# A change to a kernel

A Trainium2 kernel in raw Bass. Each change is traced through the code before it is run; then its result is given, and at the end why.

## The inputs

From the reference program:

~~~python
D_MODEL = 1024
BATCH = 1
SEQ = 1024
DEPTH = 2
CHUNK = 64
HEAD_DIM = 64
A_Q_HEADS = 8
A_KV_HEADS = 2
A_WINDOW = 128
A_WINDOW_CHUNKS = A_WINDOW // CHUNK
B_HEADS = 8
SB_BLOCK = 128
C_HEADS = 16
C_LEFT_CHUNKS = 8
C_REL_CLIP = 256
C_REL_SIZE = (CHUNK - 1) + C_REL_CLIP + 1
T5_BUCKETS = 32
T5_MAX_DIST = 128
N_GROUPS = 4
EXPERTS_PER_GROUP = 8
N_EXPERTS = N_GROUPS * EXPERTS_PER_GROUP
D_EXPERT = 512
MOE_TOP_K = 2
MOE_BLOCK = 128
DEEPNORM_ALPHA = (2 * DEPTH) ** 0.25
DEEPNORM_BETA = (8 * DEPTH) ** -0.25
LN_EPS = 1e-5
NEG_INF = -1e30
N_EVEN = (DEPTH + 1) // 2
N_ODD = DEPTH // 2
A_Q_W = A_Q_HEADS * HEAD_DIM
A_KV_W = A_KV_HEADS * HEAD_DIM
B_W = B_HEADS * HEAD_DIM
AB_SPLIT_SIZES = (A_Q_W, A_KV_W, A_KV_W, B_W, B_W, B_W)
AB_IN = sum(AB_SPLIT_SIZES)
AB_OUT = A_Q_W + B_W
C_W = C_HEADS * HEAD_DIM
kernel_name = "hybrid_swa_stickbreak_chunkattn_hmoe"
_drawn_inputs = setup_inputs
def setup_inputs(seed: int = 0) -> dict:
    key = jax.random.key(seed)
    ks = jax.random.split(key, 18)
    f32 = jnp.float32
    nrm = lambda k, shape, sc: jax.random.normal(k, shape, f32) * sc
    return {
        "x": nrm(ks[0], (BATCH, SEQ, D_MODEL), 1.0),
        "ab_w_in": nrm(ks[1], (N_EVEN, D_MODEL, AB_IN), D_MODEL ** -0.5),
        "ab_w_out": nrm(ks[2], (N_EVEN, AB_OUT, D_MODEL), AB_OUT ** -0.5 * DEEPNORM_BETA),
        "ab_sinks": nrm(ks[3], (N_EVEN, A_Q_HEADS), 0.5),
        "t5_bias": nrm(ks[4], (T5_BUCKETS, A_Q_HEADS), 0.5),
        "c_w_in": nrm(ks[5], (N_ODD, D_MODEL, 3 * C_W), D_MODEL ** -0.5),
        "c_w_out": nrm(ks[6], (N_ODD, C_W, D_MODEL), C_W ** -0.5 * DEEPNORM_BETA),
        "c_rel_bias": nrm(ks[7], (N_ODD, C_HEADS, C_REL_SIZE), 0.5),
        "ln_gain": 1.0 + nrm(ks[8], (DEPTH, 2, D_MODEL), 0.02),
        "ln_bias": nrm(ks[9], (DEPTH, 2, D_MODEL), 0.02),
        "moe_w_group": nrm(ks[10], (DEPTH, D_MODEL, N_GROUPS), D_MODEL ** -0.5),
        "moe_b_group": nrm(ks[11], (DEPTH, N_GROUPS), 0.01),
        "moe_w_router": nrm(ks[12], (DEPTH, N_GROUPS, D_MODEL, EXPERTS_PER_GROUP), D_MODEL ** -0.5),
        "moe_b_router": nrm(ks[13], (DEPTH, N_GROUPS, EXPERTS_PER_GROUP), 0.01),
        "moe_w_gate": nrm(ks[14], (DEPTH, N_EXPERTS, D_MODEL, D_EXPERT), D_MODEL ** -0.5),
        "moe_w_up": nrm(ks[15], (DEPTH, N_EXPERTS, D_MODEL, D_EXPERT), D_MODEL ** -0.5),
        "moe_w_down": nrm(ks[16], (DEPTH, N_EXPERTS, D_EXPERT, D_MODEL), D_EXPERT ** -0.5 * DEEPNORM_BETA),
    }
def setup_inputs(seed=0):
    import zlib
    import numpy as np
    out = dict(_drawn_inputs(seed))
    spreads = {}
    factors = {'ab_sinks': 25.416,
     'c_rel_bias': 2.957,
     'moe_b_group': 17.033,
     'moe_b_router': 7.258,
     't5_bias': 2.956}
    for name, (base, spread) in spreads.items():
        noise = np.random.default_rng([zlib.crc32(name.encode()), seed]).standard_normal(out[name].shape)
        drawn = base * np.exp(spread * noise) if base else spread * noise
        out[name] = jnp.asarray(drawn.astype(out[name].dtype))
    for name, factor in factors.items():
        out[name] = (out[name] * factor).astype(out[name].dtype)
    return out
~~~

## The kernel

This version passes the check below. Parts that the changes do not touch are left out, as marked.

~~~python
import math
from contextlib import ExitStack
import numpy as np
import concourse.bass as bass
import concourse.mybir as mybir
F32 = mybir.dt.float32
F32R = mybir.dt.float32r
BF16 = mybir.dt.bfloat16
I32 = mybir.dt.int32
ALU = mybir.AluOpType
ACT = mybir.ActivationFunctionType
AX = mybir.AxisListType
P = 128
SEQ = 1024
D = 1024
TILES = SEQ // P
CH = D // P
DH = 64
BANK = 512
CHUNK = 64
ALPHA = 4 ** 0.25
LN_EPS = 1e-5
NEG = -1e30
# ... lines 24 to 32 left out
SLOT_W = 4096
KB = 256
AT_X_HI, AT_X_LO, AT_ROWS, AT_WORK = 0, 32, 64, 96
AT_GATE = 185
AT_ROUTE, AT_CHOICE, AT_PICKS = 172.25, 201, 168.25
EARLY, MADE = 2, 1
# ... lines 39 to 56 left out
class Job:
    def __init__(self, m, pair):
        self.m, self.pair = m, pair
        p = pair.p
        if pair.kind == "a":
            self.cols = {Q: [(p * DH, DH, 0), (p * DH + 256, DH, DH)], K: [(512, P, 0)], V: [(640, P, 0)]}[m]
        else:
            base = {"b": {Q: 768, K: 1280, V: 1792}, "c": {Q: 0, K: 1024, V: 2048}}[pair.kind][m]
            self.cols = [(base + p * P, P, 0)]
class Layer:
    def __init__(self, pairs, first, fills):
# ... lines 68 to 87 left out
        for i, j in enumerate(self.jobs):
            so_far[self.slot[i]] += 16 * len(j.cols)
# ... lines 90 to 137 left out
class Chain:
    def __init__(self, eng, sem, base=0):
        self.eng, self.sem, self.base, self.n = eng, sem, base, 0
    def link(self, ins):
        self.n += 1
        ins.then_inc(self.sem, 1)
        self.eng.wait_ge(self.sem, self.base + self.n)
def build(nc, x, ab_w_in, ab_w_out, ab_sinks, t5_bias, c_w_in, c_w_out, c_rel_bias, ln_gain, ln_bias,
          moe_w_group, moe_b_group, moe_w_router, moe_b_router, moe_w_gate, moe_w_up, moe_w_down, out):
    ctx = ExitStack()
    with ctx:
# ... lines 149 to 159 left out
        ident = sb("ident", [P, P])
# ... lines 161 to 166 left out
        w_pair = sb("w_pair", [P, 2, TILES])
# ... lines 168 to 180 left out
        def place(kb, elements, dt=F32):
            names[0] += 1
            assert kb * 1024 + elements * (2 if dt == BF16 else 4) <= ARENA_KB * 1024
            return nc.alloc_sbuf_tensor_at(f"arena_{names[0]}", [P, elements], dt, offset=arena0 + int(kb * 1024))[:]
        class Pen:
            def __init__(self, kb):
                self.kb = kb
            def __call__(self, elements, dt=F32):
                a = place(self.kb, elements, dt)
                self.kb += (elements + 7) // 8 * 8 / KB
                return a
        x_hi = place(AT_X_HI, CH * SEQ, F32R).rearrange("p (c t) -> p c t", c=CH)
        x_lo = place(AT_X_LO, CH * SEQ, F32R).rearrange("p (c t) -> p c t", c=CH)
        rows_all = place(AT_ROWS, TILES * D).rearrange("p (t d) -> p t d", t=TILES)
        line_c = place(AT_WORK + 52, LINE_C)
        line_a = place(AT_WORK + 56, LINE_A)
        phase_sems = []
        def sems(*names):
            made = [nc.alloc_semaphore(n) for n in names]
# ... lines 200 to 215 left out
        w_raw = [place(AT_WORK + 4 * m, CH * P) for m in range(3)]
# ... lines 217 to 221 left out
        def fetch_job(eng, layer, i):
            slot = LAYERS[layer].slot[i]
            for c0, w, at in LAYERS[layer].jobs[i].cols:
# ... lines 225 to 227 left out
        first_w_hi = [place(AT_WORK + 89 + 8 * i, CH * P, F32R) for i in range(2)]
        first_w_lo = [place(AT_WORK + 93 + 8 * i, CH * P, F32R) for i in range(2)]
        first_raw = [place(kb, CH * P) for kb in (AT_WORK + 93, AT_WORK + 101, 8)]
        def raw_of(layer, i):
            return first_raw[i] if layer == 1 and i < 3 else w_raw[LAYERS[layer].slot[i]]
        y_chunks = [place(AT_ROWS + 4 * n, SEQ) for n in range(CH)]
        def y_of(layer, n):
            return w_raw[0] if layer == 0 and n == CH - 1 else y_chunks[n]
        out_slots = [place(AT_WORK + 89 + 4 * i, D) for i in range(4)] + w_raw[1:3]
# ... lines 237 to 247 left out
        def transpose_group(pe, dst_bank, rows, c0, n, stride):
            for j in range(n):
                m = pe.transpose(dst_bank[:, j * P:(j + 1) * P], rows[:, c0 + j:rows.shape[1]:stride], ident[:])
# ... lines 251 to 261 left out
        scaled, made_half, made, x1_late, early_hi = lasting_sems("scaled", "made_half", "made", "x1_late", "early_hi")
        class Load:
            def __init__(self):
# ... lines 265 to 286 left out
                def gpsimd(pool):
                    chain = Chain(pool, ident_ready)
                    chain.link(pool.memset(ident[:], 0.0))
                    chain.link(pool.affine_select(out=ident[:], in_=ident[:], compare_op=ALU.not_equal, fill=1.0,
# ... lines 291 to 381 left out
        def attention(layer, lead):
# ... lines 383 to 389 left out
            w_hi = first_w_hi + [place(WK + 32, CH * P, F32R)]
            w_lo = first_w_lo + [place(WK + 40, CH * P, F32R)]
# ... lines 392 to 398 left out
            small = place(WK + 105, 64)
            v_t = place(WK + 4, SEQ)
            if has_b:
# ... lines 402 to 404 left out
                left.append([pen(SEQ), place(AT_ROWS + 28, SEQ)])
                floor = place(WK + 8, SEQ)
# ... lines 407 to 438 left out
            B_TURN, B_PROJ, B_OUT = 4, 6, 7
# ... lines 440 to 489 left out
            def _(pe):
# ... lines 491 to 525 left out
                def turn(s, h, what):
# ... lines 527 to 531 left out
                    for b in range(4 * g, min(pair.blocks[t], 4 * g + 4)):
                        mm = pe.transpose(bank(B_TURN + h)[:, (b - 4 * g) * P:(b - 4 * g + 1) * P],
                                          probs_of(s, h)[:, b * P:(b + 1) * P], ident[:])
                    mm.then_inc(t_ready[h], 1)
                def turn_values(s, h):
# ... lines 537 to 539 left out
                    for j in range(4):
                        mm = pe.transpose(bank(B_TURN + h)[:, j * P:(j + 1) * P],
                                          v_t[:, (4 * h + j) * P:(4 * h + j + 1) * P], ident[:])
# ... lines 543 to 601 left out
            def _(act):
# ... lines 603 to 607 left out
                def keep_half(i, g):
                    job = plan.jobs[i]
                    b, kv = job.pair.n % 2, job.pair.kv
                    cols = half_cols(g)
# ... lines 612 to 614 left out
                    if job.m == Q:
                        act.mul(q_hi[b][:, cols], job_bank(i, g), DH ** -0.5).then_inc(hi_kept, 1)
                    elif job.m == K:
                        act.copy(k_hi[kv][:, cols], job_bank(i, g)).then_inc(hi_kept, 1)
# ... lines 619 to 626 left out
                def soft(s, h):
# ... lines 628 to 632 left out
                    act.activation(probs_a[s % 2][h][:, 0:ahead + nk], biased[h][:, 0:ahead + nk], ACT.Exp,
                                   bias=low[s % 2][h], scale=-1.0, accum_out=rowsum[s % 2][h]
                                   ).then_inc(e_ready[h], 1)
                def sigmoid(s, h):
# ... lines 637 to 642 left out
                    act.activation(keep[h][:, 0:pair.blocks[t] * P], score_cols(pair, t, h), ACT.Sigmoid, scale=-1.0
# ... lines 644 to 651 left out
                act.activation(small[:, 12:13], ident[:, 0:1], ACT.Exp)
# ... lines 653 to 673 left out
            def _(dve):
# ... lines 675 to 678 left out
                def keep_half(i, g):
                    job = plan.jobs[i]
                    b, kv = job.pair.n % 2, job.pair.kv
                    cols = half_cols(g)
# ... lines 683 to 686 left out
                    if job.m == Q:
                        dve.scalar_tensor_tensor(out=q_lo[b][:, cols], in0=job_bank(i, g), scalar=DH ** -0.5,
                                                 in1=q_hi[b][:, cols].bitcast(F32), op0=ALU.mult, op1=ALU.subtract
                                                 ).then_inc(proj_kept, 1)
                    elif job.m == K:
                        split_lo(dve, k_lo[kv][:, cols], job_bank(i, g), k_hi[kv][:, cols]).then_inc(proj_kept, 1)
                    else:
# ... lines 694 to 697 left out
                        if job.pair.soft:
                            dve.tensor_copy(v_t[:, cols], job_bank(i, g)).then_inc(proj_kept, 1)
# ... lines 700 to 711 left out
                def lower(s, h):
# ... lines 713 to 721 left out
                    dve.tensor_tensor_reduce(out=biased[h][:, ahead:ahead + nk], in0=score_cols(pair, t, h),
                                             in1=bias[pair.n % 2][h][:, 0:nk][:, ::-1], scale=-1.0, scalar=3.0e38,
# ... lines 724 to 729 left out
                def scale(s):
                    pair, t = plan.at(s)
                    for h in range(2):
                        dve.wait_ge(e_ready[h], s + 1)
                        ins = dve.reciprocal(recip[s % 2][h], rowsum[s % 2][h])
                    chain.link(ins)
                    for h in range(2):
                        mine = probs_of(s, h)[:, 0:pair.blocks[t] * P]
                        dve.tensor_scalar(mine, mine, recip[s % 2][h], None, ALU.mult).then_inc(p_ready[h], 1)
# ... lines 739 to 751 left out
                def keep_y(s):
# ... lines 753 to 757 left out
                    else:
                        for i in range(4):
                            a = t - 3 + i
                            ins = dve.tensor_scalar(y[:, a * P:(a + 1) * P], bank(B_OUT)[:, i * P:(i + 1) * P],
                                                    last_values[b_of(pair)][:, a:a + 1], None, ALU.add)
                        ins.then_inc(y_kept, 1)
# ... lines 764 to 776 left out
                if plan.at(0)[0].soft:
                    scale(0)
                split_w(plan.first + 1)
                for s in range(plan.steps):
# ... lines 781 to 785 left out
                    if s + 1 < plan.steps and plan.at(s + 1)[0].soft:
                        scale(s + 1)
# ... lines 788 to 796 left out
            def _(pool):
                lead.gpsimd(pool)
                chain = Chain(pool, pool_seq)
                for n in range(n_soft):
                    pool.wait_ge(bias_in[n % 2], 32 * (n // 2 + 1))
                    first = CHUNK if n_a else 0
                    for h in range(2):
# ... lines 804 to 806 left out
                        ins = pool.memset(bias[n % 2][h][CHUNK:P, width - first - CHUNK:width], NEG)
                    ins.then_inc(bias_ready, 1)
# ... lines 809 to 831 left out
        def norm_apply(act, rows, t, nth, scale_ready, normed):
            st = stats[:, t % 4, :]
            act.wait_ge(scale_ready, nth + 1)
            act.activation(rows, rows, ACT.Identity, bias=st[:, 17:18], scale=st[:, 16:17]).then_inc(normed, 1)
# ... lines 836 to 842 left out
        class MixerOut:
            def __init__(self, layer, moe):
                self.layer, self.moe = layer, moe
                n = f"_m{layer}"
                w_hi = place(AT_W_HI, CH * D, F32R).rearrange("p (c n) -> p c n", c=CH)
                w_lo = place(AT_W_LO, CH * D, F32R).rearrange("p (c n) -> p c n", c=CH)
                x_t = place(AT_WORK, D)
                gain_bias = place(AT_WORK + 4, 2 * D).rearrange("p (k n) -> p k n", k=2)
# ... lines 851 to 863 left out
                T, G, E = TILES, GROUPS, EXPERTS
# ... lines 865 to 883 left out
                one = place(AT_CHOICE, ENTRIES * E, BF16).rearrange("p (f e) -> p f e", f=ENTRIES)
                rank = place(AT_CHOICE + 1, ENTRIES)
                count_row = place(AT_CHOICE + 1.25, E)
# ... lines 887 to 890 left out
                ended = place(44, EXTRA * E).rearrange("p (j e) -> p j e", j=EXTRA)
# ... lines 892 to 899 left out
                def sync(sp):
# ... lines 901 to 913 left out
                    for cols, src in ((gain_cols, ln_gain), (bias_cols, ln_bias)):
                        sp.dma_start(cols, src[layer, 0:1, :].rearrange("o (p c) -> (o p) c", c=CH)
# ... lines 916 to 936 left out
                def keep_at_work(pe, b, n):
                    for _ in range(n):
                        pe.matmul(bank(b)[:, 0:P], ident[:], ident[:], start=True, stop=True)
                def tensor(pe):
# ... lines 941 to 959 left out
                    def ranks(g):
# ... lines 961 to 963 left out
                        for i, t in enumerate(ROUTE_GROUPS[g]):
                            cols = rank_bank(g)[:, i * E:(i + 1) * E]
                            mm = pe.matmul(cols, before_bf[:], chosen[:, t, :], start=True, stop=(t == 0))
                            if t > 0:
                                mm = pe.matmul(cols, ones_bf[:], so_far[:, t, :], start=False, stop=True)
# ... lines 969 to 1074 left out
                def vector(dve):
# ... lines 1076 to 1102 left out
                    def scale_route():
                        dve.wait_ge(par_in, 16 * N_PAR)
                        def wide(cols):
                            return cols.unsqueeze(2).to_broadcast([P, CH, G + E])
# ... lines 1107 to 1125 left out
                    def choose(g, parts=(0, 1)):
# ... lines 1127 to 1144 left out
                        if 0 in parts:
# ... lines 1146 to 1152 left out
                            for i in range(nt):
                                ins = dve.tensor_tensor(se[:, i, :].rearrange("p (g e) -> p g e", g=G),
# ... lines 1155 to 1157 left out
                            L(ins)
# ... lines 1159 to 1172 left out
                        ins = dve.tensor_tensor(chosen[:, ts, :], ones[0], ones[1], ALU.add)
                        for t in group[:-1]:
                            L(ins)
                            ins = dve.tensor_tensor(so_far[:, t + 1, :], so_far[:, t, :], chosen[:, t, :], ALU.add)
                        ins.then_inc(chosen_sent, 1)
                        dve.wait_ge(chosen_sent, g + 1)
                        t = group[-1]
                        ins = dve.tensor_tensor(so_far[:, t + 1, :], so_far[:, t, :], chosen[:, t, :], ALU.add)
                        if g == len(ROUTE_GROUPS) - 1:
                            ins.then_inc(chosen_sent, 1)
                        else:
                            L(ins)
# ... lines 1185 to 1244 left out
                def pair_weights(dve):
# ... lines 1246 to 1252 left out
                    L(dve.tensor_tensor(w_pair[:, 0, :], gate, near, ALU.mult))
                    dve.tensor_tensor(w_pair[:, 1, :], w_pair[:, 0, :], gap, ALU.mult).then_inc(weighed, 1)
# ... lines 1255 to 1314 left out
        ln_pars = place(176, 2 * D).rearrange("p (k n) -> p k n", k=2)
        ln_in = lasting_sems("ln_in")[0]
        class Moe:
            def __init__(self, layer):
# ... lines 1319 to 1328 left out
                self.raw = [place(AT_GATE, SLOT_W), place(0, SLOT_W), place(16, SLOT_W)]
                self.w_hi = [place(32 + 16 * w, SLOT_W, F32R) for w in range(3)]
                self.w_lo = [place(112 - 16 * w, SLOT_W, F32R) for w in range(3)]
                self.x_raw = [place(112 - 16 * w, SLOT_W) for w in range(3)]
# ... lines 1333 to 1337 left out
            def half_of(self, e, w, s):
                cols = slice(s * SLOT_W // 2, (s + 1) * SLOT_W // 2)
                return cols, self.src[w][bass.ds(e, 1), :, cols].rearrange("o p n -> (o p) n")
            def fetch_half(self, sp, e, w, s):
                cols, src = self.half_of(e, w, s)
                sp.dma_start(self.raw[w][:, cols], src).then_inc(self.raw_in[w][s], 16)
# ... lines 1344 to 1346 left out
            def run(self, before, combine):
# ... lines 1348 to 1354 left out
                (rows_in0, rows_in1, y_out0, y_out1, x_rows_in, x_out, cleared, w_sent, picked, tail_hi, tail_lo) = sems(
                    *[s + n for s in ("rows_in0", "rows_in1", "y_out0", "y_out1", "x_rows", "x_out", "cleared",
                                      "w_sent", "picked", "tail_hi", "tail_lo")])
# ... lines 1358 to 1379 left out
                picks, tail = combine.picks, (combine.tail_hi, combine.tail_lo)
                HALF = SLOT_W // 2
# ... lines 1382 to 1432 left out
                def _(sp):
# ... lines 1434 to 1451 left out
                    combine.weights_ahead(sp)
                    sp.wait_ge(lo_ready[UP], 1 + 2 * EXPERTS)
                    sp.wait_ge(gate_done, 1 + EXPERTS)
                    combine.rows_ahead(sp, 0)
# ... lines 1456 to 1458 left out
                    combine.fetch_rows(sp, 0)
                    sp.wait_ge(up_done, 1 + EXPERTS - 1)
                    combine.fetch_rows(sp, 1)
                    sp.wait_ge(up_done, 1 + EXPERTS)
                    combine.fetch_rows(sp, 2)
                    for t in range(3, TILES - 1):
                        combine.fetch_rows(sp, t)
# ... lines 1466 to 1468 left out
                    def first():
                        sp.wait_ge(before.lists_ready, EXTRAS)
                        for t in range(TILES - 1):
                            combine.rows_here(sp, t)
                        combine.x1_here(sp, 0)
                        combine.early_done(sp)
                    def more(j):
# ... lines 1476 to 1478 left out
                        for w in range(3):
                            for s in range(2):
                                cols, src = self.half_of(e, w, s)
                                sp.dma_start(self.x_raw[w][:, cols], src).then_inc(x_raw, 16)
                    def after():
                        sp.wait_ge(cleared, 3)
                        for t in range(TILES - 1):
                            combine.fetch_rows(sp, t, w_sent)
                        for t in range(3):
                            combine.fetch_x1(sp, t, w_sent)
                    extra_blocks(sp, count, first, more, after)
                @block.gpsimd
                def _(pool):
# ... lines 1492 to 1513 left out
                    def clear_rows():
                        for b in range(2):
                            ins = pool.memset(rows[b], 0.0)
                        ins.then_inc(rows_ready, 1)
# ... lines 1518 to 1545 left out
                    def first():
                        pool.wait_ge(before.lists_ready, EXTRAS)
                        combine.early_done(pool)
# ... lines 1549 to 1565 left out
                def _(pe):
# ... lines 1567 to 1587 left out
                    def step(e, i, b, last):
                        if not last:
# ... lines 1590 to 1599 left out
                        if last:
# ... lines 1601 to 1608 left out
                        mm_down(pe, down_hi, lambda: pe.wait_ge(lo_ready[DOWN], 1 + 2 * (e + 1)),
                                down_done if last else None).then_inc(down_done, 1)
# ... lines 1611 to 1629 left out
                        pe.wait_ge(x_y, 1 + j)
                        mm_down(pe, lambda: None, lambda: None).then_inc(x_down, 1)
                    for _ in range(FILL):
                        pe.matmul(bank(B_GATE[0]), picks[:, 0:P], picks[:, 0:BANK], start=True, stop=True)
                    pe.wait_ge(tail_lo, 2)
                    extra_blocks(pe, count, first, more, lambda: None)
                @block.scalar
                def _(act):
                    def split_half(w, e, s):
                        act.wait_ge(self.raw_in[w][s], 1 + 16 * (e + 1))
                        cols = slice(s * HALF, (s + 1) * HALF)
                        act.copy(w_hi[w][:, cols], self.raw[w][:, cols]).then_inc(hi_ready[w], 1)
                    def split(w, e):
                        act.wait_ge(used[w], 1 + e)
                        for s in range(2):
                            split_half(w, e, s)
                    before.scalar(act, lambda s: split_half(GATE, 0, s))
                    split(UP, 0)
                    act.wait_ge(before.x1_first, 16 * (TILES // 2))
                    split(DOWN, 0)
                    before.exponentials(act)
                    act.wait_ge(xt_ready, 1 + 1)
                    act.copy(c_hi[0], bank(B_XT, 2)).then_inc(xh_kept, 1)
                    act.wait_ge(xt_ready, 1 + 2)
                    act.copy(c_hi[1], bank(B_XT, 2)).then_inc(xh_kept, 1)
                    split(GATE, 1)
                    def step(e, i, b, last):
                        act.wait_ge(gate_done, 1 + e + 1)
                        act.wait_ge(h_ready, 1 + e)
                        act.activation(act_g, bank(B_GATE[b]), ACT.Silu).then_inc(act_ready, 1)
                        if e == 6:
                            act.wait_ge(before.weighed, WEIGHTS)
                            act.dma_start(w_dram.rearrange("(p n) o -> p (n o)", p=P),
                                          w_pair[:].rearrange("p k t -> p (k t)")).then_inc(w_sent, 16)
                        if e > 0 and not last:
                            act.wait_ge(up_done, 1 + e)
                            act.wait_ge(xt_ready, 1 + e + 2)
                            act.copy(c_hi[1 - b], bank(B_XT, 2)).then_inc(xh_kept, 1)
                        if e > 0:
                            split(DOWN, e)
                        if not last:
                            split(UP, e + 1)
                        act.wait_ge(ht_ready, 1 + e + 1)
                        act.wait_ge(down_done, 1 + e)
                        act.copy(h_hi, bank(B_HT)).then_inc(hh_kept, 1)
                        if has_gate(e + 2):
                            split(GATE, e + 2)
                        act.wait_ge(res_free, e + 1)
                        if not last:
                            act.wait_ge(down_done, 1 + e + 1)
                            act.copy(res[b][:, 0:BANK], bank(B_Y)).then_inc(y_act, 1)
                            return
# ... lines 1682 to 1687 stand in the diff
                        for s in range(2):
                            act.wait_ge(down_done, ALL_DOWN - 1 + s)
                            act.mul(tail[0][:, s * BANK:(s + 1) * BANK], bank(B_Y + s), w_slot).then_inc(tail_hi, 1)
                        if not combine.last:
                            combine.scale_rows(act, 0)
                        combine.scale_rows(act, 1)
                    each(step)
                    def more(j):
                        for w in range(3):
                            if w == 0:
                                act.wait_ge(x_raw, 1 + 96 * (j + 1))
                                act.wait_ge(x_down, 1 + j)
                            act.copy(w_hi[w], self.x_raw[w]).then_inc(x_hi_w, 1)
                        act.wait_ge(x_turn, 1 + j + 1)
                        act.copy(c_hi[0], bank(B_XT, 2)).then_inc(x_colh, 1)
                        act.wait_ge(x_up, 1 + j + 1)
                        act.activation(act_g, bank(B_GATE[0]), ACT.Silu).then_inc(x_act, 1)
                        act.wait_ge(x_ht, 1 + j + 1)
                        act.copy(h_hi, bank(B_HT)).then_inc(x_hth, 1)
                    count = extra_count(act)
                    def first():
                        act.wait_ge(before.lists_ready, EXTRAS)
                        combine.early_done(act)
# ... lines 1711 to 1717 stand in the diff
                def _(dve):
                    def split_half(w, e, s):
                        cols = slice(s * HALF, (s + 1) * HALF)
                        dve.wait_ge(hi_ready[w], 1 + 2 * e + s + 1)
                        split_lo(dve, w_lo[w][:, cols], self.raw[w][:, cols], w_hi[w][:, cols]
                                 ).then_inc(lo_ready[w], 1)
                    def split(w, e):
                        for s in range(2):
                            split_half(w, e, s)
                    def keep_cols(e, b):
                        dve.wait_ge(xh_kept, 1 + e + 1)
                        split_lo(dve, c_lo[b], bank(B_XT, 2), c_hi[b]).then_inc(xl_kept, 1)
                    chain, count = Chain(dve, picked), []
                    before.vector(dve)
                    split(GATE, 0)
                    split(UP, 0)
                    keep_cols(0, 0)
                    dve.wait_ge(before.x1_out, 16 * (TILES - TILES // 2))
                    split(DOWN, 0)
                    keep_cols(1, 1)
                    split(GATE, 1)
                    def step(e, i, b, last):
                        if last:
                            split_half(DOWN, e, 0)
                        elif e > 0:
                            keep_cols(e + 1, 1 - b)
                            split(DOWN, e)
                        dve.wait_ge(act_ready, 1 + e + 1)
                        dve.wait_ge(up_done, 1 + e + 1)
                        dve.wait_ge(ht_ready, 1 + e)
                        dve.tensor_tensor(hid, act_g, bank(B_UP), ALU.mult).then_inc(h_ready, 1)
                        if not last:
                            split_half(UP, e + 1, 0)
                        dve.wait_ge(hh_kept, 1 + e + 1)
                        split_lo(dve, h_lo, bank(B_HT), h_hi).then_inc(hl_kept, 1)
                        if not last:
                            split_half(UP, e + 1, 1)
                        if e == 4:
                            before.pair_weights(dve)
                        if e == 5:
                            place_weights()
                        if e == 6:
                            find_tokens()
                        if 8 <= e < 8 + TILES:
                            pick(e - 8)
                        if has_gate(e + 2):
                            split(GATE, e + 2)
                        elif not last:
                            dve.wait_ge(gate_done, 1 + EXPERTS)
                            before.plan_extras(dve)
                        else:
                            split_half(DOWN, e, 1)
                            count.append(extra_count(dve))
                            combine.split_early(dve, 0)
                            if combine.last:
                                combine.make(dve, 0)
                        if not last:
                            dve.wait_ge(down_done, 1 + e + 1)
                            dve.wait_ge(res_free, e + 1)
                            dve.tensor_copy(res[b][:, BANK:2 * BANK], bank(B_Y + 1)).then_inc(y_dve, 1)
                            return
                        dve.wait_ge(y_out[0], 8 * EXPERTS)
                        dve.wait_ge(x_rows_in, 16)
                        for s in range(2):
                            cols = slice(s * BANK, (s + 1) * BANK)
                            dve.wait_ge(tail_hi, s + 1)
                            dve.scalar_tensor_tensor(out=tail[1][:, cols], in0=bank(B_Y + s), scalar=w_slot,
                                                     in1=tail[0][:, cols].bitcast(F32), op0=ALU.mult,
                                                     op1=ALU.subtract).then_inc(tail_lo, 1)
                        if not combine.last:
                            combine.make(dve, 0)
                    def place_weights():
                        pairs = slot_rows[:, LAST, 1:2]
                        chain.link(dve.tensor_copy(last_pair, pairs))
                        chain.link(dve.tensor_scalar(pair_tile, pairs, 8, None, ALU.arith_shift_right))
                        chain.link(dve.tensor_copy(pair_tile_f, pair_tile))
                        chain.link(dve.tensor_scalar(last_pair, last_pair, float(TILES), None, ALU.mult))
                        chain.link(dve.scalar_tensor_tensor(out=last_pair, in0=pair_tile_f,
                                                            scalar=1.0 - 2 * P * TILES, in1=last_pair,
                                                            op0=ALU.mult, op1=ALU.add))
                        chain.link(dve.tensor_copy(w_place, last_pair))
                    def find_tokens():
                        chain.link(dve.tensor_copy(last_token, slot_rows[:, LAST, 0:1]))
                        chain.link(dve.tensor_scalar(token_in, tile_from[:], last_token, None, ALU.add))
                    def pick(t):
                        dve.tensor_scalar(picks[:, t * P:(t + 1) * P], iota_cols[:], token_in[:, t:t + 1], None,
                                          ALU.is_equal)
                    each(step)
                    def more(j):
                        for w in range(3):
                            dve.wait_ge(x_hi_w, 1 + 3 * j + w + 1)
                            ins = split_lo(dve, w_lo[w], self.x_raw[w], w_hi[w])
                        ins.then_inc(x_w, 1)
                        dve.wait_ge(x_colh, 1 + j + 1)
                        split_lo(dve, c_lo[0], bank(B_XT, 2), c_hi[0]).then_inc(x_cols, 1)
                        dve.wait_ge(x_act, 1 + j + 1)
                        dve.tensor_tensor(hid, act_g, bank(B_UP), ALU.mult).then_inc(x_h, 1)
                        dve.wait_ge(x_hth, 1 + j + 1)
                        split_lo(dve, h_lo, bank(B_HT), h_hi).then_inc(x_htl, 1)
                        dve.wait_ge(x_down, 1 + j + 1)
                        dve.tensor_copy(rows[0], bank(B_Y, 2)).then_inc(x_y, 1)
                    def first():
                        combine.rows_here(dve, 5)
                        combine.rows_here(dve, 6)
# ... lines 1822 to 1828 stand in the diff
            def __init__(self, layer):
                self.layer, self.last = layer, layer == 1
                self.firsts = [place(kb, D) for kb in (128, 136, 140, 112, 120, 96, 104, 160)]
# ... lines 1832 to 1838 stand in the diff
                self.picks = place(AT_PICKS, SEQ, F32R)
            def fetch_x1(self, sp, t, sem):
                sp.dma_start(self.x1[t], x1_dram[t * P:(t + 1) * P, :]).then_inc(sem, 16)
            def rows_ahead(self, sp, group):
                if group == 0 and not self.last:
                    fetch_job(sp, 1, 2)
                for t in range(4 * group, min(4 * group + 4, self.ahead)):
                    self.fetch_x1(sp, t, x1_in[group])
            def weights_ahead(self, sp):
                if not self.last:
                    for i in range(2):
                        fetch_job(sp, 1, i)
            def fetch_rows(self, sp, t, sem=None):
                both = o_dram[2 * t * P:2 * (t + 1) * P, :].rearrange("(p k) d -> p k d", k=2)
                sp.dma_start(self.firsts[t], both[:, 0, :]).then_inc(sem or rows_in[t], 16)
                sp.dma_start(self.seconds[t], both[:, 1, :]).then_inc(sem or rows_in[t], 16)
            def last_rows(self, sp):
                self.rows_ahead(sp, 1)
                self.fetch_rows(sp, TILES - 1)
                for t in range(self.ahead, TILES):
                    self.fetch_x1(sp, t, x1_late)
            def rows_here(self, eng, t):
                eng.wait_ge(rows_in[t], 16 + 32 * (self.layer + 1))
            def x1_here(self, eng, t):
                if t < self.ahead:
                    eng.wait_ge(x1_in[t // 4], 64 * (self.layer + 1 if t < 4 else 1))
                else:
                    eng.wait_ge(x1_late, 16 * (TILES - self.ahead))
            def split_early_hi(self, act, i):
                if not self.last:
                    act.wait_ge(raw_in[i], raw_before[1][i] + LAYERS[1].landed[i])
                    split_hi(act, first_w_hi[i], first_raw[i]).then_inc(early_hi, 1)
            def split_early(self, dve, i):
                if not self.last:
                    dve.wait_ge(early_hi, i + 1)
# ... lines 1874 to 1880 stand in the diff
                if t >= MADE:
                    ins = self.scale(act, self.seconds, 1, t)
                ins.then_inc(scaled, 1)
            def was_scaled(self, eng, t):
                eng.wait_ge(scaled, TILES * self.layer + t + 1)
            def was_made(self, eng, t):
                eng.wait_ge(made, MADE * self.layer + t + 1)
            def early_done(self, eng):
                self.was_scaled(eng, EARLY - 1)
                self.was_made(eng, MADE - 1)
            def weigh_second(self, dve, t):
                return dve.scalar_tensor_tensor(out=self.firsts[t], in0=self.seconds[t],
                                                scalar=w_pair[:, 1, t:t + 1], in1=self.firsts[t],
                                                op0=ALU.mult, op1=ALU.add)
            def add_x1(self, dve, t):
                return dve.scalar_tensor_tensor(out=self.firsts[t], in0=self.x1[t], scalar=ALPHA,
# ... lines 1897 to 1903 stand in the diff
                self.add_x1(dve, t).then_inc(made, 1)
            def make_again(self, dve, chain, t):
                chain.link(self.weigh_second(dve, t))
                chain.link(self.add_x1(dve, t))
            def begin(self):
                layer, last, rows = self.layer, self.last, self.rows
                firsts, seconds, x1 = self.firsts, self.seconds, self.x1
                n = f"_c{layer}"
                (summed, added, var_ready, root_ready, scale_ready, normed, gained, shifted, ended, turned,
                 hi_kept, lo_kept, out_done, chain_sem) = sems(*[s + n for s in (
                     "summed", "added", "var_ready", "root_ready", "scale_ready", "normed", "gained",
                     "shifted", "ended", "turned", "hi_kept", "lo_kept", "out_done", "chain")])
                dst = out[0] if last else x2_dram
                whole = (TILES - 2, TILES - 1) if last else ()
                shared = [t for t in range(TILES) if t not in whole]
                write_order = (0, 1, 2, 3, 4, 6, 5, 7) if last else range(TILES)
                def held(t):
                    return sum_banks(t) if t in whole else rows[t]
                def tile_ended(eng, t):
                    if t in whole:
                        eng.wait_ge(ended, whole.index(t) + 1)
                    else:
                        eng.wait_ge(shifted, shared.index(t) + 1)
                pairs_of_banks = 4 if last else 2
                def sum_banks(t):
                    return bank(2 * (t % 4), 2) if last else bank(2 + 2 * (t % 2), 2)
                def sync(sp):
                    self.last_rows(sp)
                    for t in write_order:
                        tile_ended(sp, t)
                        sp.dma_start(dst[t * P:(t + 1) * P, :], rows[t]).then_inc(out_done, 16)
                    sp.wait_ge(out_done, 16 * TILES)
                def gpsimd(pool):
                    pool.wait_ge(ln_in, 32 * (layer + 1))
                    for i, t in enumerate(shared):
                        norm_gain(pool, rows[t], ln_pars[:, 0, :], i, normed, gained)
                        norm_shift(pool, rows[t], ln_pars[:, 1, :], i, gained, shifted)
                def sum_up(pe, t):
                    if t >= pairs_of_banks:
                        pe.wait_ge(added, t - pairs_of_banks + 1)
# ... lines 1944 to 1958 stand in the diff
                def act_norm(act, t):
                    norm_root(act, t, var_ready, root_ready)
                    if t not in whole:
                        norm_apply(act, rows[t], t, shared.index(t), scale_ready, normed)
                def add(dve, chain, t):
                    dve.wait_ge(summed, t + 1)
                    if t in self.by_vector:
                        self.rows_here(dve, t)
                        chain.link(dve.scalar_tensor_tensor(out=sum_banks(t), in0=firsts[t],
                                                            scalar=w_pair[:, 0, t:t + 1], in1=sum_banks(t),
                                                            op0=ALU.mult, op1=ALU.add))
                    if t < MADE:
                        self.was_made(dve, t)
                        ins = dve.tensor_tensor(held(t), firsts[t], sum_banks(t), ALU.add)
                    else:
                        self.x1_here(dve, t)
                        ins = dve.scalar_tensor_tensor(out=held(t), in0=x1[t], scalar=ALPHA, in1=sum_banks(t),
                                                       op0=ALU.mult, op1=ALU.add)
                    ins.then_inc(added, 1)
                def moments(dve, chain, t):
                    dve.wait_ge(added, t + 1)
                    norm_begin(dve, held(t), t, chain, var_ready)
                def finish(dve, chain, t):
                    if t not in whole:
                        norm_scale(dve, t, chain, root_ready, scale_ready)
                        return
                    st = stats[:, t % 4, :]
                    dve.wait_ge(ln_in, 32 * (layer + 1))
                    chain.link(dve.scalar_tensor_tensor(out=held(t), in0=held(t), scalar=st[:, 12:13],
                                                        in1=ln_pars[:, 0, :], op0=ALU.subtract, op1=ALU.mult))
                    dve.wait_ge(root_ready, t + 1)
                    chain.link(dve.reciprocal(st[:, 16:17], st[:, 15:16]))
                    dve.scalar_tensor_tensor(out=rows[t], in0=held(t), scalar=st[:, 16:17],
                                             in1=ln_pars[:, 1, :], op0=ALU.mult, op1=ALU.add).then_inc(ended, 1)
                def scalar(act, split_w=None, keep_half=None, first_split=None):
                    def keep_tile(t):
                        if t == 0:
                            act.wait_ge(added, self.ahead)
                            first_split()
                        for g in (2 * t, 2 * t + 1):
                            act.wait_ge(turned, g + 1)
                            split_hi(act, cols_of(x_hi, g % 2, g // 2), by_chunk(g % 2)).then_inc(hi_kept, 1)
                    self.scale_rows(act, 2)
                    for t in range(TILES):
                        if t >= 1:
                            act_norm(act, t - 1)
                        if 1 <= t < TILES - 2:
                            self.scale_rows(act, t + 2)
                        if not last and t == 1:
                            act.wait_ge(added, 2)
                            split_w(2)
                        if t >= 3 and not last:
                            keep_tile(t - 3)
                    act_norm(act, TILES - 1)
                    if not last:
# ... lines 2014 to 2018 left out
                def vector(dve, split_w=None, keep_half=None):
# ... lines 2020 to 2026 left out
                    for t in range(TILES):
# ... lines 2028 to 2033 left out
                        if not last and t == 1:
                            split_w(2)
                        if t >= 3 and not last:
                            keep_tile(t - 3)
                    finish(dve, chain, TILES - 1)
                    if not last:
# ... lines 2040 to 2045 left out
                def tensor(pe, project=None):
                    for t in range(TILES if last else 4):
                        sum_up(pe, t)
                    if last:
# ... lines 2050 to 2101 left out
        for layer in range(2):
            phase(lambda: attention(layer, lead()))
            moe, combine = Moe(layer), Combine(layer)
            phase(lambda: moe.run(MixerOut(layer, moe), combine))
            lead = combine.begin
        phase(combine.run)
# ... lines 2108 to 2122 left out
~~~

## The check

Each version is built for the chip and then run in the instruction-level simulator with its race detector on. The run must end, and the outputs must be finite and agree with the reference within bounds. A version can fail by a data race, a semaphore race, a deadlock, NaN or inf, wrong values, a read of memory that it has not written, or a refusal by the build. The simulator fills memory that was never written with NaN and refuses most reads of bytes that still belong to an earlier tile.

## Change 1, to the kernel above

~~~diff
--- before.py
+++ after.py
@@ -1682,6 +1682,7 @@
                         act.wait_ge(lo_ready[GATE], 1 + 2 * EXPERTS)
                         for i in range(2):
                             combine.split_early_hi(act, i)
+                        combine.make_diags(act)
                         if combine.last:
                             combine.scale_rows(act, 0)
                         act.wait_ge(x_rows_in, 16)
@@ -1711,7 +1712,8 @@
                     def after():
                         act.wait_ge(w_sent, 16 + 32 * (TILES - 1) + 16 * 3)
                         combine.scale(act, combine.firsts, 0, 0).then_inc(tail_hi, 1)
-                        combine.scale(act, combine.seconds, 1, 1).then_inc(tail_hi, 1)
+                        if not combine.last:
+                            combine.scale(act, combine.seconds, 1, 1).then_inc(tail_hi, 1)
                     extra_blocks(act, count, first, more, after)
                     act.activation(stats[:, 0, 19:20], ident[:, 0:1], ACT.Sqrt)
                 @block.vector
@@ -1822,7 +1824,7 @@
                         before.mark_extras(dve)
                         before.keep_extras(dve)
                     def after():
-                        dve.wait_ge(tail_hi, 2 + EARLY)
+                        dve.wait_ge(tail_hi, 2 + combine.scaled_early)
                         combine.make_again(dve, chain, 0)
                     extra_blocks(dve, count[0], first, more, after)
         class Combine:
@@ -1832,7 +1834,9 @@
                 self.seconds = [place(kb, D) for kb in (132, 144, 148, 116, 124, 100, 108, 164)]
                 self.rows = [place(AT_ROWS + 4 * t, D) for t in range(TILES)]
                 self.ahead = TILES if self.last else TILES // 2
-                self.by_vector = (1, 3, 5, 7) if self.last else (1, 4, 5, 6, 7)
+                self.by_vector = () if self.last else (1, 4, 5, 6, 7)
+                self.scaled_early = EARLY - self.last
+                self.diags = [[place(AT_GATE + t + k / 2, P) for t in range(TILES)] for k in range(2)]
                 homes = (32, 36, 40, 12) + ((16, 20, 24, 28) if self.last else ())
                 self.x1 = [place(kb, D) for kb in homes] + self.rows[self.ahead:]
                 self.tail_hi, self.tail_lo = place(156, D, F32R), place(152, D, F32R)
@@ -1874,7 +1878,15 @@
                     split_lo(dve, first_w_lo[i], first_raw[i], first_w_hi[i])
             def scale(self, act, what, k, t):
                 return act.mul(what[t], what[t], w_pair[:, k, t:t + 1])
+            def make_diags(self, act):
+                if self.last:
+                    for t in range(MADE, TILES):
+                        for k in range(2):
+                            ins = act.mul(self.diags[k][t], ident[:], w_pair[:, k, t:t + 1])
+                    ins.then_inc(scaled, 1)
             def scale_rows(self, act, t):
+                if self.last and t >= MADE:
+                    return
                 self.rows_here(act, t)
                 if t not in self.by_vector:
                     ins = self.scale(act, self.firsts, 0, t)
@@ -1897,7 +1909,7 @@
                                                 in1=self.firsts[t], op0=ALU.mult, op1=ALU.add)
             def make(self, dve, t):
                 self.rows_here(dve, t)
-                self.was_scaled(dve, t)
+                self.was_scaled(dve, t + self.last)
                 self.weigh_second(dve, t).then_inc(made_half, 1)
                 self.x1_here(dve, t)
                 dve.wait_ge(made_half, MADE * self.layer + t + 1)
@@ -1944,15 +1956,18 @@
                         if t - pairs_of_banks in whole:
                             pe.wait_ge(ended, whole.index(t - pairs_of_banks) + 1)
                     if t >= MADE:
-                        self.was_scaled(pe, t)
+                        self.was_scaled(pe, 1 if last else t)
+                        if last:
+                            self.rows_here(pe, t)
+                    by = [self.diags[k][t] if last else ident[:] for k in range(2)]
                     pick = self.picks[:, t * P:(t + 1) * P]
                     for s in range(2):
                         cols = slice(s * BANK, (s + 1) * BANK)
                         into = sum_banks(t)[:, cols]
                         if t >= MADE:
-                            pe.matmul(into, ident[:], seconds[t][:, cols], start=True, stop=False)
+                            pe.matmul(into, by[1], seconds[t][:, cols], start=True, stop=False)
                             if t not in self.by_vector:
-                                pe.matmul(into, ident[:], firsts[t][:, cols], start=False, stop=False)
+                                pe.matmul(into, by[0], firsts[t][:, cols], start=False, stop=False)
                         pe.matmul(into, pick, self.tail_hi[:, cols], start=(t < MADE), stop=False)
                         mm = pe.matmul(into, pick, self.tail_lo[:, cols], start=False, stop=True)
                     mm.then_inc(summed, 1)
~~~

### Trace

1. The hunks in order.
   - ACT last step: `combine.make_diags(act)` goes between `split_early_hi` and the first `scale_rows`.
   - ACT `after()`: the `seconds` scaling of row 1 and its `tail_hi` increment become layer 0 only.
   - DVE `after()`: the wait becomes `2 + combine.scaled_early`.
   - `Combine.__init__`: `by_vector` is `()` in the last layer, and `scaled_early` and `diags` are new ([P, 128] F32, at 185 + t + k/2 KiB).
   - `make_diags` is new, and `scale_rows` returns at once for t >= 1 in the last layer. Both touch `scaled`.
   - `make` waits `was_scaled(dve, t + self.last)`.
   - `sum_up`: PE waits tile 1's count plus `rows_here`, and the stationary operand is a diagonal instead of `ident`.

2. Count of `scaled`. Layer 0 calls `scale_rows` for 0, 1 and 2, then t+2 for t=1..5 (3..7), which gives 8. `make_diags` adds nothing there.
   Layer 1: `make_diags` issues 14 muls and increments once on the last, giving 9. `scale_rows(act, 0)` gives 10. The calls for 1, 2 and 3..7 return at once, so the final value is 10.
   Waits in layer 1: `make(0)` asks 8+1+1=10, `early_done` asks `was_scaled(1)`=10, and PE asks 10 for every t >= 1. In layer 0, `make(0)` asks 1, and PE asks t+1. Every wait is reachable and none asks 11 or more.

3. Could 10 be met by other increments than meant? Both increments come from ACT, whose queue is strict FIFO according to the Trainium skill's PSUM page. Value 10 means the diagonals and the scaled `firsts[0]` are both complete. A wait at 9 would have let DVE read an unscaled row, and `t + self.last` avoids that.

4. Could it deadlock? ACT at e=31 waits `lo_ready[GATE] >= 1+2*EXPERTS`, which DVE reaches at step 29 through `split(GATE, e + 2)`. Then come the diagonals, then `scale_rows(0)`, which waits `rows_in[0]` as before. Of ACT's work, DVE's `make(0)` needs only that. The diagonals wait on nothing new, so no cycle is added.

5. Bytes of the diagonals. Each is 128*4 = 512 bytes. t=1,k=0 starts at 186 KiB, k=1 at 186.5, and t=7,k=1 ends at 193. Steps of 0.5 KiB do not overlap.
   The range lies in `raw[GATE]` (185..201). Its readers are ACT's own copies and DVE's `split_lo`, and its writers are the fetches. ACT waited on `raw_in` for each half, and the `lo_ready[GATE]` wait covers DVE's last read. So the overwrite is ordered.

6. Does anything in layer 1 write 186..193 afterwards? `firsts` and `seconds` lie in 96..152 and 160..168, tails in 152..160, picks in 168.25..172.25, and `ln_pars` in 176..184. `x1` lies in 12..44, and `rows` in 64..96.
   `first_raw` and `first_w_hi` share the range, but `weights_ahead`, `rows_ahead` and `split_early` touch them only under `not self.last`. Combine's output goes from `rows[t]`, not `out_slots`.
   Extra blocks write `w_hi` 32..80 and `x_raw`/`w_lo` 80..128. Some Moe and MixerOut buffers are left out. Still, layer 0 keeps `first_w_hi` and `first_w_lo[0]` in 185..197 through the same extra blocks, made by `split_early_hi` and `split_early` before them and not remade in `after()`. That range is therefore spared there.

7. Inputs of the diagonals. `w_pair` is written by `pair_weights` at e=4, and ACT waited `before.weighed` at e=6. The scale operand `w_pair[:, k, t:t+1]` is the [P,1] form already used in `scale`. `ident` has been ready since the start. Output is F32 in SBUF, legal for ACT.

8. Matmul arithmetic. `lhsT.T @ rhs` with diag(w) gives w[p]*row[p], the token's weight per partition. Here k=1 goes with `seconds` and k=0 with `firsts`, as in `scale` and `weigh_second`.
   Both operands are F32, as `ident` and the rows were. With `by_vector` empty, each t >= 1 runs seconds (start=True), firsts, tail_hi, tail_lo (stop=True). The two halves of `sum_banks` are separate banks, so the start in one does not clear the other.
   Tile 0 still starts at the pick matmul. No row is weighted twice: `scale_rows` returns for t >= 1, and DVE's `by_vector` branch in `add` is off.

9. PE's row reads. `rows_here(pe, t)` asks 16+64=80 on `rows_in[t]`: base 16, 32 in layer 0, 32 in layer 1. Row 7 arrives in `last_rows` with the same semaphore. The old order came through ACT's scaling, and this wait replaces it.
   After extra blocks, rows 0..6 are refetched on `w_sent`, which only ACT waits on at 16+224+48. PE reads those rows in the following `phase`. The body of `phase` is left out, so whatever joins the engines between phases is unseen. Since semaphores are taken from `phase_sems` per phase, a join is likely, but this is the least closed point.

10. The removed `rows_here(act, 1)`: did someone lean on it through `early_done`? Previously `scaled` at 10 implied row 1 had landed (136 and 144 KiB), and now it does not.
    - SP's `first()` waits `rows_here` for 0..6 itself before fetching `x_raw`.
    - ACT's first extra write waits `x_raw`, hence after SP's waits. DVE's `w_lo` waits `x_hi_w`, after that.
    - `c_hi[0]` and `c_lo[0]` come later still on those two engines.
    - Pool's writes are partly left out. Printed are the memsets of `rows[b]`. The fetch of row 1 waits `up_done` of expert 30, which suggests 136 and 144 hold the column buffers rather than Pool's. Nothing printed gives Pool a write to row 1's bytes.

11. `after()` in the last layer. `tail_hi` holds 2 from the tail, plus 1 from `scale(firsts, 0, 0)`, so 3. DVE waits `2 + (EARLY - True)` = 3, then `make_again(0)`. Row 1 is refetched raw, which is right because the diagonal weighs it. Layer 0 stays at 4. Without extras neither side runs, as before.

12. PSUM turns in the last layer. For t >= 4, PE waits `added` t-3, and the `whole` waits are unchanged. DVE's `add` waits `summed`, then writes once and increments `added`. Removing the linked instruction shortens `chain`, which counts itself in `link`. For t >= MADE, x1 is added through `x1_here`. The bank handover is intact.

13. Weighing: the counts agree, the arithmetic matches and the new bytes are free. The riskiest access is PE's direct read of `diags` and unscaled rows. It is closed by `self.was_scaled(pe, 1 if last else t)` and `self.rows_here(pe, t)`. What remains is the unseen join between phases after refetched rows, and the unseen placements near 186..193. The forecast is a pass.

Verdict before the run: it passes the check (chance of passing: 84 in 100).

### Result

The version passed the check. It also gave the right result on a Trainium2 chip.

## Why change 1 passed

A near version failed with a data race:

~~~text
RaceCondition: Single-core race (core 0)
READ(arena_232_19322) without proper synchronization with prior op WRITE(arena_232_19322) which is Activation instruction #1476, but this READ is only synchronized with Activation instructions through #1475.
Prior Instruction I-25495 : ACT Activation wait:S[sum_rows0]>=80 out=[dt.float32@arena_232_19322_set:[[1024, 128], [1, 1024]]] in=[dt.float32@arena_232_19322_set:[[1024, 128], [1, 1024]], 0, dt.float32@w_pair_set:[[16, 128], [1, 1]], 0] func=ActivationFunctionType.Identity  update:S[scaled]++1
[cut]
~~~

From that version to this one:

~~~diff
--- before.py
+++ after.py
@@ -1910,5 +1910,5 @@
             def make(self, dve, t):
                 self.rows_here(dve, t)
-                self.was_scaled(dve, t)
+                self.was_scaled(dve, t + self.last)
                 self.weigh_second(dve, t).then_inc(made_half, 1)
                 self.x1_here(dve, t)
~~~

In the last layer `scaled` starts at 8. `make_diags` increments it once, on its last mul, giving 9. `scale_rows(act, 0)` then gives 10, and no later call adds to it. DVE's `make(dve, 0)` reads `firsts[0]` in `weigh_second`, so it must wait for 10. `self.was_scaled(dve, t + self.last)` asks 8 + 1 + 1 = 10.

The near version kept `self.was_scaled(dve, t)`, which asks 9, a count that the diagonals alone meet. The message names the pair's writer: I-25495, an ACT Identity activation scaled by `w_pair`, waiting on `sum_rows0` >= 80 and incrementing `scaled`. It is Activation instruction #1476, and the READ is ordered only through #1475. The READ is likely DVE's `weigh_second`, and #1475 is likely the last diagonal mul. The rule comes from the message: a count made up of the writing engine's own compute increments, as `scaled` is here, by itself orders a reader behind that engine's compute instructions only through the last one whose increment it covers.

For PE, value 10 also covers all 14 diagonals, since the ScalarE queue is strict FIFO by the Trainium skill's PSUM page. `self.rows_here(pe, t)` replaces the arrival order that ACT's scaling used to carry.

The trace in hindsight. The forecast was right. Steps 2 and 3 decided it: they count 9 after the diagonals and 10 after `firsts[0]`, and step 3 names the race that a wait at 9 would allow. The near run confirms that exactly. Steps 6 and 10 rested partly on left-out placements and Pool lines, and step 9 on the left-out body of `phase`. The result shows no fault there on the paths this run took. Whether it took the extra-block path, with its `after()` and the refetched rows, is not shown. Step 13 named PE's read as the riskiest access, while the near run shows DVE's wait in `make`, already closed in step 3.

To carry over. When an added instruction increments a semaphore that other engines already count, recount every wait on it: unless another wait already covers the write it protects, each must ask for an increment that covers that write, such as the write's own or a later one from the same engine's compute, not for the new one before it.
